# A change to a kernel

A Trainium2 kernel in raw Bass. Each change is traced through the code before it is run; then its result is given, and at the end why.

## The inputs

From the reference program:

~~~python
D_MODEL = 1024
BATCH = 1
SEQ = 512
DEPTH = 2
DEC_BATCH = 8
DEC_SEQ = 1
PAST_LEN = 1024
PAGE_SIZE = 128
ROPE_THETA = 10000.0
LN_EPS = 1e-5
NEG_INF = -1e30
ALPHA = (2 * DEPTH) ** 0.25
BETA = (8 * DEPTH) ** -0.25
N_EVEN = (DEPTH + 1) // 2
N_ODD = DEPTH // 2
WINDOW = 128
SWA_HEADS = 8
SWA_KV_HEADS = 2
SWA_HEAD_DIM = 64
SWA_GROUP = SWA_HEADS // SWA_KV_HEADS
RET_HEADS = 8
RET_DK = 64
RET_DV = 64
RET_CHUNK = 128
SWA_Q_W = SWA_HEADS * SWA_HEAD_DIM
SWA_KV_W = SWA_KV_HEADS * SWA_HEAD_DIM
RET_QK_W = RET_HEADS * RET_DK
RET_V_W = RET_HEADS * RET_DV
EVEN_SPLITS = (SWA_Q_W, SWA_KV_W, SWA_KV_W, RET_QK_W, RET_QK_W, RET_V_W, RET_V_W)
EVEN_IN_W = SWA_Q_W + 2 * SWA_KV_W + 2 * RET_QK_W + 2 * RET_V_W
EVEN_OUT_W = SWA_Q_W + RET_V_W
MLA_HEADS = 8
MLA_Q_RANK = 256
MLA_KV_RANK = 128
MLA_NOPE = 64
MLA_ROPE = 32
MLA_V = 64
MLA_IN_W = MLA_Q_RANK + MLA_KV_RANK + MLA_ROPE
MLA_ROW_W = MLA_KV_RANK + MLA_ROPE
Q_BLOCK = 128
N_MEM = 256
MEM_HEADS = 4
MOE_TOP_K = 2
~~~

The reference program's inputs, by name, type and shape:

~~~text
x_prompt: float32 [1, 512, 1024]
x_sample: float32 [8, 1, 1024]
mem_prompt: float32 [1, 256, 1024]
cache_swa_k: float32 [1, 8, 128, 2, 64]
cache_swa_v: float32 [1, 8, 128, 2, 64]
state_ret: float32 [1, 8, 8, 64, 64]
cache_mla: float32 [1, 80, 128, 160]
page_table: int32 [8, 8]
cache_mem_k: float32 [2, 8, 256, 4, 64]
cache_mem_v: float32 [2, 8, 256, 4, 64]
w_in_even: float32 [1, 1024, 2816]
swa_sink: float32 [1, 8]
ret_gn_g: float32 [1, 512]
ret_gn_b: float32 [1, 512]
w_out_even: float32 [1, 1024, 1024]
w_in_odd: float32 [1, 1024, 416]
mla_q_norm: float32 [1, 256]
mla_kv_norm: float32 [1, 128]
w_uq: float32 [1, 256, 768]
w_uk: float32 [1, 128, 8, 64]
w_uv: float32 [1, 128, 8, 64]
w_out_odd: float32 [1, 512, 1024]
w_mem_q: float32 [2, 1024, 256]
w_mem_k: float32 [2, 1024, 256]
w_mem_v: float32 [2, 1024, 256]
w_mem_o: float32 [2, 256, 1024]
moe_w_group: float32 [2, 1024, 4]
moe_b_group: float32 [2, 4]
moe_w_router: float32 [2, 1024, 16]
moe_b_router: float32 [2, 16]
moe_w_in: float32 [2, 16, 1024, 512]
moe_w_out: float32 [2, 16, 256, 1024]
ln_g: float32 [2, 3, 1024]
ln_b: float32 [2, 3, 1024]
~~~

## The kernel

This version passes the check below. Parts that the changes do not touch are left out, as marked.

~~~python
from contextlib import ExitStack
import numpy as np
import concourse.bass as bass
from concourse import mybir
F32 = mybir.dt.float32
I32 = mybir.dt.int32
U32 = mybir.dt.uint32
ALU = mybir.AluOpType
ACT = mybir.ActivationFunctionType
AX = mybir.AxisListType
P = 128
D = 1024
KD = D // P
SEQ = 512
DB = 8
T = SEQ + DB
HALF = T // 2
NT = 5
# ... lines 19 to 46 left out
def tile_cols(t):
    return slice(t * P, t * P + ROWS[t])
# ... lines 49 to 107 left out
    before = np.arange(NE)[None, :] < np.arange(NE)[:, None]
# ... lines 109 to 119 left out
MLA_BLOCKS = [(n, h, 2, 128 * (n + 1)) for n in range(4) for h in range(0, 8, 2)]
def sliding_steps(n):
    out = [("S", 0), ("S", 1), ("W", 0)]
    for i in range(n):
        out += [("T", i)] + ([("S", i + 2)] if i + 2 < n else []) + [("W", i + 1), ("O", i)]
    return out
def latent_steps(n):
    out = [("S", 0), ("S", 1)]
    for i in range(n):
        out += ([("S", i + 2)] if i + 2 < n else []) + [("T", i)] + ([("O", i - 1)] if i else [])
    return out + [("O", n - 1)]
# ... lines 131 to 135 left out
def keys(text):
    return [tuple(int(w) if w.isdigit() else w for w in word.split(".")) for word in text.split()]
MEM_PE = [keys("""y.0 skT y.1 sU.0 sU.1 y.2 sU.2 sU.3 retG.3 x.0 x.1 sO x.2 sOt y.3 retG.4 mq.0 mq.1 S.0 x.3 mq.2 S.1 T.0 S.2
                  mq.3 O.0 T.1 S.3 T.2 y.4 kc.0 O.1 T.3 kc.1 O.2 mo.0 x.4 mo.1 mq.4 mo.2 ms kc.2 kc.3 O.3 ms2 mo.3 mT xm.0 mO
                  xm.1 mo.4 xm.2 lg.0 lg.1 xm.3 lg.2 xm.4 lg.3 rt.0 rt.1 rt.2 rt.4 rt.3"""),
          keys("""y.0 y.1 x.0 y.2 x.1 y.3 x.2 y.4 mq.0 mq.1 x.3 S.0 S.1 mq.2 mq.3 T.0 S.2 O.0 T.1 mo.0 T.2 x.4 O.1 O.2 mq.4 S.3
                  mo.1 mo.2 kc.0 kc.1 T.3 O.3 ms kc.2 kc.3 ms2 mo.3 mT xm.0 xm.1 xm.2 mO mo.4 xm.3 lg.0 lg.1 lg.2 rt.0 rt.1 xm.4 lg.3
                  rt.2 rt.4 rt.3""")]
MEM_DVE = [keys("""st.0 n.0 st.1 su.0 su.1 n.1 su.2 st.2 su.3 xa.0 n.2 xa.1 so ga.1 xa.2 qz g.4 ga.2 ga.0 st.3 n.3 mx.0 ga.3 sc.0
                   xa.3 mx.1 mx.2 sc.1 sc.2 mx.3 sc.3 st.4 n.4 xa.4 sm.0 sm.1 sm.2 nm.0 nm.2 rm ga.4 nm.1 rsc sm.3 xm.0 nm.3 xm.1
                   sm.4 xm.2 nm.4 xm.3 xm.4"""),
           keys("""qz st.0 n.0 st.1 xa.0 n.1 ga.0 st.2 xa.1 n.2 ga.1 st.3 st.4 n.3 xa.2 n.4 ga.2 xa.3 mx.0 mx.1 ga.3 sc.0 sc.1
                   mx.2 sc.2 sm.0 xa.4 ga.4 nm.0 mx.3 sm.1 sc.3 sm.2 nm.1 nm.2 rm rsc sm.3 xm.1 nm.3 xm.0 xm.2 sm.4 xm.3 nm.4 xm.4""")]
MEM_ACT = [keys("""kst qs tg.3 xa.0 xa.1 xa.2 tg.4 qm.0 qm.1 ex.0 qm.2 xa.3 tc.0 ex.1 ex.2 qm.3 oc.0 tc.1 ex.3 tc.2 kc.0 oc.1 tc.3
                   kc.1 oc.2 xa.4 qm.4 qw kc.2 kc.3 oc.3 rex mT xm.0 mO xm.1 lc.0 lc.1 xm.2 xm.3 lc.2 xm.4 lc.3"""),
           keys("""xa.0 xa.1 qm.0 xa.2 qm.1 xa.3 ex.0 ex.1 qm.2 qm.3 tc.0 oc.0 ex.2 tc.1 tc.2 xa.4 oc.1 oc.2 qm.4 qw ex.3 kc.0
                   kc.1 tc.3 kc.2 kc.3 oc.3 rex mT xm.1 xm.0 mO xm.2 lc.0 lc.1 xm.3 lc.2 xm.4 lc.3""")]
MEM_POOL = keys("""vm.0 vm.1 vm.2 vm.3 st.0 st.1 st.2 g.4 st.3 st.4 sm.0 sm.1 sm.2 sm.3 sm.4""")
def memory_job(l, name, *rest):
    norm_of = {"y": ("y", 3 * l), "x": ("xT", 3 * l), "mo": ("y", 3 * l + 1), "xm": ("xT", 3 * l + 1), "kc": ("kcT", l), "ms": ("msS", l),
               "S": ("memS", l), "T": ("memT", l), "O": ("memO", l), "mT": ("msT", l), "mO": ("msO", l)}
# ... lines 157 to 160 left out
    return (*norm_of.get(name, (name, l)), *rest)
PAGE_PE = keys("""pcT.0 pcT.1 pcT.2 pcT.3 pcT.4 pS.0 pcT.5 row.0 pcT.6 pcT.7 pS.1 row.1 pT.0 pTn.0 pT.1 pTn.1 pO.0 pO.1 pOt""")
PAGE_ACT = keys("""pcT.1 pcT.3 pcT.5 pcT.6 exp.0 exp.1 pT.0 pTn.0 pT.1 pTn.1 pO.0 pO.1""")
PAGE_DVE = keys("""pcT.0 pcT.2 pcT.4 max.0 pcT.7 scale.0 max.1 scale.1""")
# ... lines 165 to 174 left out
    for b in range(BLOCKS_M):
        out += [("H", b + 1)] if b + 1 < BLOCKS_M else []
        out += [("T", b)]
        out += [("X", b + 2)] if b + 2 < BLOCKS_M else []
        out += [("Y", b)]
    return out
# ... lines 181 to 186 stand in the diff
LAST_ADDS = [(4, 0), (0, 0), (1, 0), (4, 1), (0, 1), (2, 0), (1, 1), (3, 0), (2, 1), (3, 1)]
LAST_DVE = [tuple(int(w) if w.isdigit() else w for w in word.split(".")) for word in
            "s.0 u.0 s.1 f.0 u.1 s.2 f.1 u.2 s.3 f.2 u.3 s.4 f.3 u.4 f.4".split()]
COMBINE_DVE = keys("""a.0 b.0 a.1 s.0 b.1 n.0 a.2 s.1 x.0 r.0 b.2 n.1 a.3 s.2 x.1 r.1 b.3 n.2 a.4 s.3 x.2 r.2 b.4 n.3 s.4 x.3 r.3 n.4 x.4 r.4""")
def psum_jobs():
    jobs = []
    jobs += [("xT", -1, t) for t in range(NT)]
    jobs += [("qa", j) for j in range(4)] + [("ka",), ("va",)]
    jobs += [("kaTok",), ("qr", 0)]
    for step, i in sliding_steps(len(SWA_BLOCKS)):
        jobs += SWA_WEAVE[i] if step == "W" else [("swa" + step, i)]
    jobs += SWA_SAMPLE
    for n in range(4):
        jobs += [("retS", n), ("retK", n)] + RET_WEAVE.get(("K", n), [])
        jobs += [("retO", n), ("retU", n)] + RET_WEAVE.get(("U", n), [])
        if n:
            jobs += [("retG", n - 1)]
    for l in range(DEPTH):
# ... lines 205 to 216 stand in the diff
        if l == 0:
            jobs += [("memF", 1, 0), ("memF", 1, 1), ("rank", 0), ("mkv", 1, 0), ("table", 0), ("mkv", 1, 1)]
        else:
            jobs += [("rank", 1), ("table", 1)]
        for s, b in block_order():
            jobs += [("moe" + s, l, b)] + ([("mkT", 1)] if (l, s, b) == (0, "H", 0) else [])
    jobs += [("cmb", t) for t in LAST_TILES]
    return jobs
def decoder_step(nc, io, outs):
# ... lines 226 to 230 left out
    W = []
# ... lines 232 to 243 left out
    for l in range(DEPTH):
# ... lines 245 to 248 left out
        else:
            piece(("uk",), io["w_uk"][0].rearrange("c h n -> c (h n)"), (512,), ("ukT",))
# ... lines 251 to 253 left out
            piece(("uq",), io["w_uq_split"].rearrange("(k p) n -> p k n", p=P), (2, 768), ("qrope", 4))
# ... lines 255 to 283 left out
        before = held.setdefault(slot, [])
# ... lines 285 to 288 left out
    with ExitStack() as ctx:
# ... lines 290 to 347 left out
        qrT = part(4, T)
# ... lines 349 to 359 left out
        S = part(4, 64)
# ... lines 361 to 442 left out
        q_lat = part(8, T)
# ... lines 444 to 446 left out
        qrT2 = part(2, T)
        qrS = decay[:, :, :].rearrange("p (a b) (c e) -> p a (b c) e", a=4, e=32)
        qlS = part(DB, 32)
        kvg = cosf[:, 0:P]
        qg = part(2)
        ukT = part(4, P)
# ... lines 453 to 484 left out
        spill_s = [{n: sem(f"spill{l}_{n}") for n in ("weights_in", "xs_in", "pe", "act", "dve", "y_out", "steps", "table_in", "table", "tokens")} for l in range(DEPTH)]
        n_stored = [0]
        def pair(key):
            return PS[:, J[key] % 4, :]
        def full(eng, key):
            n = J[key]
            eng.wait_ge(pair_full[n % 4], n // 4 + 1)
        def free(ins, key):
            ins.then_inc(pair_free[J[key] % 4], 1)
        def taken(eng, key):
            n = J[key]
            eng.wait_ge(pair_free[n % 4], n // 4 + 1)
# ... lines 497 to 651 left out
        def _(pool):
# ... lines 653 to 788 left out
            for n in range(1, 4):
                if n > 1:
                    full(pool, ("retO", n - 1))
                pool.tensor_tensor(qd, qrT[:, :, tile_cols(n)], qdec[:, :, :], ALU.mult).then_inc(s["qd_ready"], 1)
# ... lines 793 to 810 left out
            steps = {"vm": masked_values, "g": lambda n: power(st[0:8, 16:24]), "st": tile_power, "sm": tile_power}
# ... lines 812 to 842 left out
        def _(pe):
# ... lines 844 to 868 left out
            def attention_steps(kind, score, apply):
                blocks = BLOCKS[kind]
                base = A0[kind]
                def step_s(i):
                    key = att_key(kind, "S", i)
                    o = open_(key)
                    close(score(i, o, blocks[i]), key)
                def step_t(i):
                    key = att_key(kind, "T", i)
                    o = open_(key)
                    g, w = blocks[i][2:]
                    pe.wait_ge(s["probs_ready"], base + i + 1)
                    b = pbuf[:, (base + i) % 2, :].rearrange("p (g w) -> p g w", g=g)
                    for c in range(w // P):
                        for h in range(g):
                            col = (c * g + h) * P
                            mm = pe.transpose(o[:, col:col + P], b[:, h, c * P:c * P + P], ident[:, :])
                    close(mm, key)
                def step_o(i):
                    key = att_key(kind, "O", i)
                    o = open_(key)
                    taken(pe, att_key(kind, "T", i))
                    g, w = blocks[i][2:]
                    v = pT[:, (base + i) % 2, :].rearrange("p (c g q) -> p c g q", g=g, q=P)
                    close(apply(i, o, blocks[i], v), key)
                return {"S": step_s, "T": step_t, "O": step_o}
            def attention(kind, score, apply, order, between=None):
                steps = {**attention_steps(kind, score, apply), "W": between}
                for st_, i in order:
                    steps[st_](i)
# ... lines 899 to 980 left out
            def swa_score(i, o, blk):
                n, h0, g, w = blk
# ... lines 983 to 989 left out
            def swa_apply(i, o, blk, v):
                n, h0, g, w = blk
# ... lines 992 to 997 left out
            def between(n):
                for key in SWA_WEAVE[n]:
                    project(key)
# ... lines 1001 to 1047 left out
            steps = {"kwT": window_keys, "swS": window_scores, "swR": window_rows,
# ... lines 1049 to 1176 left out
            def memory_stage(l):
# ... lines 1178 to 1191 left out
                def score(i, o, blk):
# ... lines 1193 to 1200 left out
                def apply(i, o, blk, v):
# ... lines 1202 to 1278 left out
                steps = {**retention_tail, "y": project, "x": lambda t: transpose_x(3 * l, t), "mq": queries,
# ... lines 1280 to 1284 left out
            def experts(l):
# ... lines 1286 to 1379 left out
                steps = {"X": step_x, "H": step_h, "T": step_t, "Y": step_y}
                for st_, b in block_order():
                    steps[st_](b)
                    if (l, st_, b) == (0, "H", 0):
# ... lines 1384 to 1390 left out
                with pe.If(spill_count > 0):
# ... lines 1392 to 1402 left out
                    for j in range(SPILL):
# ... lines 1404 to 1416 left out
                        if l:
                            pe.wait_ge(sem_["act"], 3 * j + 3)
                            pe.wait_ge(sem_["dve"], per_dve * j + 6)
                            for t in range(NT):
                                if t == NT - 1:
                                    pe.wait_ge(sem_["dve"], per_dve * j + 7)
                                for h in range(2):
                                    mm = pe.matmul(PS[0:ROWS[t], t % 4, 512 * h:512 * h + 512], spill_hot[:, tile_cols(t)],
# ... lines 1425 to 1429 left out
            def held_blocks():
                pe.wait_ge(s["held_ready"], 2)
                for t in LAST_TILES:
# ... lines 1433 to 1435 left out
                    for i in range(2):
                        b = SCATTERED[1] + i
                        taken(pe, ("moeY", 1, b))
                        if t < NT - 1:
                            for h in range(2):
                                mm = pe.matmul(o[0:r, 512 * h:512 * h + 512], held_rows[:, i, tile_cols(t)],
                                               ybuf[:, b % 2, 512 * h:512 * h + 512], start=(i == 0), stop=(i == 1))
                        else:
                            for q in range(4):
                                mm = pe.matmul(o[32 * q:32 * q + r, 0:256], held_rows[:, i, tile_cols(t)],
                                               ybuf[:, b % 2, 256 * q:256 * q + 256], start=(i == 0), stop=(i == 1), **quarter(q))
                    close(mm, key)
            def latent_attention():
# ... lines 1449 to 1456 left out
                def oin(t):
# ... lines 1458 to 1460 left out
                    for c in range(2):
                        landed(pe, ("oin", c))
                        for k in range(4):
                            for q, cols in enumerate(LATENT_GROUPS if t == NT - 1 else [slice(0, 416)]):
                                mm = pe.matmul(o[32 * q:32 * q + ROWS[t], 0:cols.stop - cols.start], xT[:, 4 * c + k, tile_cols(t)],
                                               wview(("oin", c))[:, k, cols], start=(c == 0 and k == 0), stop=(c == 1 and k == 3), **quarter(q))
                    close(mm, key)
                def latent_keys():
                    key = ("ukT",)
# ... lines 1470 to 1475 left out
                def query_half(j, h):
                    key = ("qn", j)
# ... lines 1478 to 1485 left out
                steps = {"xT": transpose_x, "oin": oin, "oinT": oin_back, "ukT": latent_keys, "qn": lambda j: query_half(j, 0)}
                for key in LATENT_PE:
                    steps[key[0]](*key[1:])
# ... lines 1489 to 1492 left out
                def q_rope(t):
                    key = ("qrope", t)
                    o = open_(key)
                    for k in range(2):
                        mm = pe.matmul(o[0:ROWS[t], 0:256], cqT[:, k, tile_cols(t)], uq[:, k, 512:768],
                                       start=(k == 0), stop=(k == 1))
                    close(mm, key)
                def q_rope_back(t):
                    key = ("qrT", t)
                    o = open_(key)
                    pe.wait_ge(s["qrtok_ready"], t + 1)
                    if t < 4:
                        for c in range(2):
                            mm = pe.transpose(o[:, c * P:c * P + P], qr_tok[:, t % 2, c * P:c * P + P], ident[:, :])
                    else:
# ... lines 1508 to 1531 stand in the diff
                    for h in range(h0, h0 + g):
                        b, c = 32 * (h % 4), h // 4
                        mm = pe.matmul(o[:, h - h0, 0:w], qrT2[b:b + 32, c, n * P:n * P + P], krT4[b:b + 32, 0:w],
                                       start=False, stop=True, **({"tile_position": (b, 0)} if b == 96 else {}))
                    return mm
                def apply(i, o, blk, v):
                    n, h0, g, w = blk
# ... lines 1539 to 1545 stand in the diff
                    key = ("pkT", g)
                    o = open_(key)
                    for c in range(8):
                        mm = pe.transpose(o[:, c * P:c * P + P], natr[:, (8 * g + c) * P:(8 * g + c + 1) * P], ident[:, :])
                    close(mm, key)
                wide = lambda r0: {"tile_position": (0, 96)} if r0 == 96 else {}
                key = ("pN",)
                o = open_(key)
                for i in range(2):
                    pe.matmul(o[:, 512 * i:512 * i + 8], qlS[:, 4 * i:4 * i + 4, :].rearrange("p b h -> p (b h)"), ckvT[:, 512:520],
                              start=True, stop=False)
                    mm = pe.matmul(o[:, 512 * i:512 * i + 8], qrS[:, 0, 4 * i:4 * i + 4, :].rearrange("p b h -> p (b h)"),
# ... lines 1558 to 1565 left out
                def page_scores(i):
# ... lines 1567 to 1572 left out
                    for h in range(2):
                        for b in requests:
                            pe.matmul(pair(key)[rows_of(b), 512 * h:512 * h + 512], qlS[:, b, :], turned_pages[b][:, 512 * h:512 * h + 512],
                                      start=True, stop=False, skip_group_check=True, **wide(32 * (b % 4)))
                        for pg in range(4):
                            col = 512 * h + pg * P
                            for b in requests:
                                mm = pe.matmul(pair(key)[rows_of(b), col:col + P], qrS[:, pg, b, :], krp[:, 2 * b + h, :],
# ... lines 1581 to 1612 left out
                steps = {"pcT": page_latents, "pS": lambda i: open_(("pS", i)), "row": page_scores, "pT": page_probs,
                         "pTn": new_probs, "pO": page_outputs, "pOt": outputs_back}
                for key in PAGE_PE:
                    steps[key[0]](*key[1:])
# ... lines 1617 to 1632 left out
        CHUNKS += [(("qr", j), qrT[:, j, :]) for j in range(4)] + [(("kr", j), krT[:, j, :]) for j in range(4)]
        def halves(ap):
            if ap.shape[1] == 1024:
                return ap.rearrange("p (a b) -> p a b", a=2)[:, :, 0:HALF]
            return ap.rearrange("p (a b) -> p a b", a=2)
        def score_view(kind, i):
            g, w = BLOCKS[kind][i][2:]
            return pair(att_key(kind, "S", i)).rearrange("p (g w) -> p g w", g=g)[:, :, 0:w]
# ... lines 1641 to 1644 left out
        def raw_gate(what, i):
            flat = xT[:, :, :].rearrange("p k n -> p (k n)")
            if what == "g":
                return flat[:, 0:1024].rearrange("p (t n) -> p t n", t=4)
            return flat[0:8, 1024 + 256 * i:1280 + 256 * i]
        def gate_views(what, i):
            if what == "g":
# ... lines 1652 to 1654 left out
        def _(act):
            def copy(dst, src):
                return act.activation(dst, src, ACT.Copy)
            def take(key, dst, src):
                full(act, key)
                free(copy(dst, src(pair(key)) if callable(src) else src), key)
# ... lines 1661 to 1664 left out
            def take_xT(i, tiles=range(NT)):
                for t in tiles:
                    r = ROWS[t]
                    if i >= 0:
                        key = ("xT", i, t)
                        full(act, key)
                        dst, src = lambda k: xT[:, k, tile_cols(t)], lambda k: pair(key)[:, chunk_cols(k, r)]
                        gained(dst, src, i, range(SHARE - 1))
                        act.wait_ge(shared[t], i + 1)
                        free(gained(dst, src, i, range(SHARE - 1, SHARE)), key)
                        continue
                    take(("xT", i, t), xT[:, :, tile_cols(t)].rearrange("p (a k) q -> p a k q", a=2),
# ... lines 1677 to 1684 left out
            def take_memory(key):
                if key[0] == "memF":
                    l, m = key[1:]
                    take(key, memF[l][:, :, m * P:m * P + P], lambda o: o.rearrange("p (k q) -> p k q", k=KD))
                elif key[0] == "mkv":
                    l, m = key[1:]
                    full(act, key)
                    copy(mk[l][:, m, :], pair(key)[:, 0:256])
                    free(copy(mv[:, l, m, :], pair(key)[:, 512:768]), key)
                else:
                    take(key, mkT[:, key[1], :, :], lambda o: o[:, 0:512].rearrange("p (c q) -> p c q", c=2))
            def swap(i):
# ... lines 1697 to 1700 left out
                for q in range(4):
                    a, b = 32 * q, 32 * (q ^ 1)
                    ins = copy(halves(swapb[a:a + 32, i % 2, :]), halves(pair(key)[b:b + 32, :]))
# ... lines 1704 to 1707 left out
            for kv in range(2):
                ins = copy(kaD[64 - 64 * kv:128 - 64 * kv, kv, :], kaD[64 * kv:64 * kv + 64, kv, :])
# ... lines 1710 to 1712 left out
            copy(v_tok[:, 0:4, 0:P], pair(key)[:, 0:512].rearrange("p (t n) -> p t n", t=4))
            free(copy(v_tok[0:8, 4, 0:P], pair(key)[0:8, 512:640]), key)
            def take_projected(key):
# ... lines 1716 to 1719 left out
                elif key[0] == "vr":
                    i = key[1]
                    take(key, v_tok[:, 0:4, P + 256 * i:P + 256 * i + 256], lambda o: o.rearrange("p (t n) -> p t n", t=4))
# ... lines 1723 to 1726 left out
                else:
                    full(act, key)
                    for i in range(2):
                        copy(v_tok[0:8, 4, P + 256 * i:P + 256 * i + 256], pair(key)[32 * i:32 * i + 8, 0:256])
# ... lines 1731 to 1733 left out
            def between(n):
                for key in SWA_WEAVE[n]:
                    take_projected(key)
            key = ("kaTok",)
            full(act, key)
            copy(ka_tok[:, :], pair(key)[:, 0:P])
            free(copy(sRs[0:8, :], pair(key)[0:8, P:2 * P]), key)
            take_projected(("qr", 0))
            def attention_steps(kind):
                base = A0[kind]
                blocks = BLOCKS[kind]
                def exps(i):
                    n = base + i
                    g = blocks[i][2]
                    act.wait_ge(s["negmax_ready"], n + 1)
                    if kind == "swa":
                        act.activation(sinke[:, n % 2, :], sinke[:, n % 2, :], ACT.Exp)
                    for h in range(g):
                        ins = act.activation(prob_view(kind, i)[:, h, :], score_view(kind, i)[:, h, :], ACT.Exp,
                                             bias=negmax[:, n % 2, h:h + 1], scale=SCALE[kind],
                                             accum_out=rowsum[:, n % 2, h:h + 1])
                    free(ins, att_key(kind, "S", i))
                def probs_turned(i):
                    cols = blocks[i][2] * blocks[i][3]
                    take(att_key(kind, "T", i), pT[:, (base + i) % 2, 0:cols], lambda o: o[:, 0:cols])
                def outputs(i):
                    n, h0, g, w = blocks[i]
                    if kind == "mla":
                        take(att_key(kind, "O", i), ctxT[:, h0:h0 + g, tile_cols(n)],
                             lambda o: o[:, 0:g * P].rearrange("p (g q) -> p g q", g=g))
                    elif kind == "swa":
                        take(att_key(kind, "O", i), o_swa[h0 // 4][:, :, tile_cols(n)],
                             lambda o: o[:, 0:256].rearrange("p (c q) -> p c q", c=2))
                    else:
                        take(att_key(kind, "O", i), qmT[:, :, tile_cols(n)],
                             lambda o: o[:, 0:256].rearrange("p (c q) -> p c q", c=2))
                return exps, probs_turned, outputs
            def sliding_attention(between):
                exps, probs_turned, outputs = attention_steps("swa")
                n = len(SWA_BLOCKS)
                exps(0)
                exps(1)
                between(0)
                for i in range(n):
                    probs_turned(i)
                    if i + 2 < n:
# ... lines 1780 to 1786 stand in the diff
                for i in range(n):
                    if i + 1 < n:
                        exps(i + 1)
# ... lines 1790 to 1795 stand in the diff
                n_rows[0] += 1
                act.wait_ge(s["row_neg"], n_rows[0])
                if sink:
                    act.activation(st[0:count, 27:28], st[0:count, 27:28], ACT.Exp)
                act.activation(dst[0:count, 0:w], dst[0:count, 0:w], ACT.Exp, bias=st[0:count, 26:27], scale=scale,
                               accum_out=st[0:count, 28:29]).then_inc(s["row_exp"], 1)
            sliding_attention(between)
            for kv in range(2):
                for h in range(2):
                    copy(qas[64 * kv:64 * kv + 64, h::2, :], qaT[64 * h:64 * h + 64, 2 * kv:2 * kv + 2, 512:520])
            for key in SWA_SAMPLE_ACT:
# ... lines 1807 to 1810 left out
                elif key == ("raw",):
                    for i in range(2):
                        ins = copy(raw_gate("vgs", i), pair(("vgs",))[64 + 32 * i:72 + 32 * i, 0:256])
                    free(ins, ("vgs",))
                    take(("g", 1), raw_gate("g", 1), lambda o: o.rearrange("p (t n) -> p t n", t=4))
                elif key == ("kwT",):
                    take(key, pbuf[:, 0, :], lambda o: o)
                elif key == ("swS",):
                    take(key, sTs.rearrange("p (b k h) -> p k b h", b=8, k=2),
                         lambda o: o.rearrange("p (k n) -> p k n", k=2)[:, :, 0:32].rearrange("p k (b h) -> p k b h", b=8))
                elif key == ("swT",):
                    take(key, pTs_sw, lambda o: o[:, 0:64])
                elif key == ("swO",):
                    take(key, o_swa_s, lambda o: o[:, 0:32].rearrange("p (c b) -> p c b", c=4))
            def take_gated(n):
                r = ROWS[n]
                take(("retG", n), oT[:, 4:8, tile_cols(n)], lambda o: o[:, 0:4 * r].rearrange("p (c q) -> p c q", c=4))
            for n in range(4):
                for at_ in ("K", "U"):
                    for key in RET_WEAVE.get((at_, n), []):
# ... lines 1831 to 1833 left out
            def sample_keys():
# ... lines 1835 to 1837 left out
                free(ins, ("skT",))
            def state_queries():
                act.wait_ge(s["q_state_zero"], 1)
                for par in range(2):
                    rows_ = slice(64 * par, 64 * par + 64)
                    ins = copy(q_state[rows_, :, par:8:2], qrT[rows_, :, 512:520].rearrange("p c b -> p b c"))
                ins.then_inc(s["q_state_ready"], 1)
            def memory_stage(l):
                exps, probs_turned, outputs = attention_steps(f"mem{l}")
# ... lines 1847 to 1850 left out
                def queries(t):
                    r = ROWS[t]
                    take(("mq", l, t), qmT[:, :, tile_cols(t)], lambda o: o[:, 0:2 * r].rearrange("p (c q) -> p c q", c=2))
                def wide_queries():
                    taken(act, ("mq", l, 4))
                    act.wait_ge(s["q_wide_zero"], l + 1)
                    for h in range(4):
                        q = 64 * (h % 2)
                        ins = copy(q_wide[q:q + 64, h // 2, :, h], qmT[q:q + 64, h // 2, 512:520])
                    ins.then_inc(s["q_wide_ready"], 1)
                def row_exps():
# ... lines 1862 to 1867 left out
                    free(ins, key)
                steps = {"kst": sample_keys, "tg": take_gated, "qs": state_queries,
                         "xa": lambda t: take_xT(3 * l, range(t, t + 1)), "xm": lambda t: take_xT(3 * l + 1, range(t, t + 1)),
                         "qm": queries, "ex": exps, "tc": turned, "oc": outputs, "qw": wide_queries,
                         "kc": lambda g: take(("kcT", l, g), KcT[:, g % 2, :, :, :], lambda o: o.rearrange("p (a b c) -> p a b c", a=2, b=2)),
                         "rex": row_exps,
                         "mT": lambda: take(("msT", l), pTm, lambda o: o[:, 0:512].rearrange("p (i c r) -> p i c r", i=2, c=2)),
                         "mO": lambda: take(("msO", l), qmT[:, :, 512:520], lambda o: o[:, 0:16].rearrange("p (c b) -> p c b", c=2)),
                         "lc": lambda t: take(("lg", l, t), logitT[:, tile_cols(t)], lambda o: o[:, 0:ROWS[t]])}
                for key in MEM_ACT[l]:
                    steps[key[0]](*key[1:])
            def experts(l):
# ... lines 1880 to 1886 left out
                for v, name in enumerate(("dest", "gate")):
                    act.wait_ge(s[name + "_sums"], l + 1)
                    copy(table_rows[:, v, :], pair(("table", l))[:, 512 * v:512 * v + P]).then_inc(s[name + "_rows"], 1)
# ... lines 1890 to 1896 left out
                def step_x(b):
# ... lines 1898 to 1901 left out
                    free(gained_rows(pair(key), xsT[:, b % 2, :, :]), key)
# ... lines 1903 to 1908 left out
                def step_y(b):
# ... lines 1910 to 1915 left out
                    free(act.activation(ybuf[:, b % 2, :], pair(key), ACT.Copy, scale=slot_gate[:, b:b + 1]), key)
                steps = {"X": step_x, "H": step_h, "T": lambda b: None, "Y": step_y}
                for st_, b in block_order():
                    steps[st_](b)
                    if (l, st_, b) == (0, "H", 0):
# ... lines 1921 to 1937 left out
            def latent_attention():
                def back(t):
# ... lines 1940 to 1943 left out
                    for c in range(2):
                        act.activation(cqT[:, c, tile_cols(t)], o[:, c * P:c * P + r], ACT.Copy, scale=qg[:, c:c + 1])
                    copy(ckvT[:, tile_cols(t)], o[:, 2 * P:2 * P + r])
                    free(copy(krT4[:, tile_cols(t)], o[:, 3 * P:3 * P + r]), key)
# ... lines 1948 to 1967 left out
                    row_squares(2, t, t)
                steps = {"xT": turned, "oin": latent_squares, "oinT": back,
                         "ukT": lambda: take(("ukT",), ukT, lambda o: o[:, 0:512].rearrange("p (c q) -> p c q", c=4))}
                for key in LATENT_IN:
                    if key == ("oinT", 0):
                        act.wait_ge(s["odd_in"], 32)
# ... lines 1974 to 1993 stand in the diff
                    if b >= 6:
                        full(act, ("pS", 0))
                    take(("pcT", b), turned_pages[b], lambda o: o)
                def page_exps(i):
                    key = ("pS", i)
                    n_rows[0] += 1
                    act.wait_ge(s["row_neg"], n_rows[0])
                    v = srow[i]
                    act.activation(v[:, 1024:1032], v[:, 1024:1032], ACT.Exp, bias=st[:, 26:27], scale=SCALE["mla"], accum_out=st[:, 29:30])
                    free(act.activation(v[:, 0:1024], pair(key), ACT.Exp, bias=st[:, 26:27], scale=SCALE["mla"],
                                        accum_out=st[:, 28:29]), key)
                steps = {"pcT": page_latents, "exp": page_exps,
                         "pT": lambda i: take(("pT", i), pTp[:, i, :, :], lambda o: o.rearrange("p (g r) -> p g r", g=NPAGE)),
                         "pTn": lambda i: take(("pTn", i), pTn[0:8, i, :], lambda o: o[0:8, 0:P]),
                         "pO": lambda i: take(("pO", i), ctx_row[:, i, :], lambda o: o[:, 0:P])}
                for key in PAGE_ACT:
                    steps[key[0]](*key[1:])
                key = ("pOt",)
                full(act, key)
                for i in range(2):
                    ins = copy(ctxT[:, :, 512 + 4 * i:516 + 4 * i].rearrange("p h b -> p b h"),
                               pair(key)[:, i * P:i * P + P].rearrange("p (b h) -> p b h", b=4)[:, :, 0:8])
                free(ins, key)
                for j in range(4):
                    take(("uv", j), halves(oT[:, j, :]), halves)
# ... lines 2019 to 2031 left out
        def _(dve):
            steps = [0]
            def link(ins):
                ins.then_inc(s["vec_step"], 1)
                steps[0] += 1
                dve.wait_ge(s["vec_step"], steps[0])
            dve.wait_ge(s["rope_in"], 16 * 2)
            def rotate_keys(i, key):
                own = [(slice(64 * kv, 64 * kv + 64), kaD[64 * kv:64 * kv + 64, kv, :]) for kv in range(2)]
                for rows_, dst in own:
                    ins = dve.tensor_tensor(halves(dst), halves(pair(key)[rows_, :]), halves(cosf[rows_, :]), ALU.mult)
                free(ins, key)
# ... lines 2044 to 2047 left out
            def rotate_chunk(i):
# ... lines 2049 to 2054 left out
                d = halves(dst)
                free(dve.tensor_tensor(d, halves(pair(key)), halves(cosf[:, :]), ALU.mult), key)
                link(dve.tensor_tensor(swapb[:, i % 2, :], swapb[:, i % 2, :], sinf[:, :], ALU.mult))
                dve.tensor_tensor(dst, dst, swapb[:, i % 2, :], ALU.add).then_inc(s["rope_done"], 1)
            def gate(what, i):
                g, o = gate_views(what, i)
                dve.wait_ge(s["g_exp"], GATES.index((what, i)) + 1)
                link(dve.tensor_scalar(g, g, 1.0, None, ALU.add))
                link(dve.reciprocal(g, g))
                if (what, i) == ("g", 0):
                    free(dve.tensor_tensor(g, o, g, ALU.mult), ("g", 0))
                    taken(dve, ("g", 0))
                    return
                taken(dve, ("g", 1) if what == "g" else ("vgs",))
                link(dve.tensor_tensor(g, raw_gate(what, i), g, ALU.mult))
            def between(n):
                for key in SWA_WEAVE[n]:
                    if key[0] in ("qr", "kr"):
                        rotate_chunk((5 if key[0] == "qr" else 9) + key[1])
            for i in range(6):
                rotate_chunk(i)
            def attention_steps(kind):
                base = A0[kind]
                blocks = BLOCKS[kind]
                def maxima(i):
                    n = base + i
                    m = n % 2
                    t, h0, g, w = blocks[i]
                    full(dve, att_key(kind, "S", i))
                    v = score_view(kind, i)
                    if kind == "swa":
                        link(dve.tensor_tensor(v, v, band[:, 256 - w:256].unsqueeze(1).to_broadcast([P, g, w]), ALU.add))
                    if kind == "mla":
                        d = v[:, :, w - P:w]
                        link(dve.tensor_tensor(d, d, band[:, P:256].unsqueeze(1).to_broadcast([P, g, P]), ALU.add))
                    link(dve.tensor_reduce(rowmax[:, m, 0:g], v, AX.X, ALU.max))
                    if kind == "swa":
                        sk = sinkb[:, h0:h0 + g]
                        link(dve.scalar_tensor_tensor(rowmax[:, m, 0:g], rowmax[:, m, 0:g], SCALE[kind], sk, ALU.mult, ALU.max))
                        dve.tensor_scalar(negmax[:, m, 0:g], rowmax[:, m, 0:g], -1.0, None, ALU.mult)
                        dve.tensor_tensor(sinke[:, m, 0:g], sk, rowmax[:, m, 0:g], ALU.subtract).then_inc(s["negmax_ready"], 1)
                    else:
                        dve.tensor_scalar(negmax[:, m, 0:g], rowmax[:, m, 0:g], -SCALE[kind], None, ALU.mult
                                          ).then_inc(s["negmax_ready"], 1)
                def scale(i):
                    m = (base + i) % 2
                    g = blocks[i][2]
                    taken(dve, att_key(kind, "S", i))
                    rsum = rowsum[:, m, 0:g]
                    if kind == "swa":
                        link(dve.tensor_tensor(rsum, rsum, sinke[:, m, 0:g], ALU.add))
                    link(dve.reciprocal(rsum, rsum))
                    for h in range(g):
                        v = prob_view(kind, i)[:, h, :]
                        ins = dve.tensor_scalar(v, v, rowsum[:, m, h:h + 1], None, ALU.mult)
                    ins.then_inc(s["probs_ready"], 1)
                return maxima, scale
            def sliding_attention(between):
                maxima, scale = attention_steps("swa")
# ... lines 2114 to 2118 left out
                between(0)
                for i in range(n):
# ... lines 2121 to 2123 left out
                    between(i + 1)
            def latent_blocks(between):
                maxima, scale = attention_steps("mla")
                n = len(MLA_BLOCKS)
                maxima(0)
                for i in range(n):
                    if i + 1 < n:
                        maxima(i + 1)
                    scale(i)
                    between(i)
            n_rows = [0]
            def window_rows_softmax():
# ... lines 2136 to 2138 left out
                free(dve.tensor_copy(v, pair(key)[0:64, 0:P]), key)
# ... lines 2140 to 2162 left out
            sliding_attention(between)
# ... lines 2164 to 2171 left out
            def decayed_scores(n):
                full(dve, ("retS", n))
                free(dve.tensor_tensor(retP, pair(("retS", n)).rearrange("p (h q) -> p h q", h=8), decay[:, :, :], ALU.mult), ("retS", n))
            def decayed_keys(n):
                full(dve, ("retK", n))
                free(dve.tensor_tensor(kd.rearrange("p (h e) -> p h e", h=8), pair(("retK", n))[:, 0:512].rearrange("p (h e) -> p h e", h=8),
                                       small[:, 0:8].unsqueeze(2).to_broadcast([P, 8, 64]), ALU.mult), ("retK", n))
            def new_state(n):
# ... lines 2180 to 2182 left out
                if n == 0:
                    dve.tensor_copy(S[0:64, :, :], u[0:64, :, 0:64])
                    free(dve.tensor_copy(S[64:P, :, :], u[64:P, :, 64:P]), key)
                    return
                taken(dve, ("retU", n - 1))
                link(dve.tensor_tensor(S, S, small[:, 8:12].unsqueeze(2).to_broadcast([P, 4, 64]), ALU.mult))
                dve.tensor_tensor(S[0:64, :, :], u[0:64, :, 0:64], S[0:64, :, :], ALU.add)
                free(dve.tensor_tensor(S[64:P, :, :], u[64:P, :, 64:P], S[64:P, :, :], ALU.add), key)
# ... lines 2191 to 2313 left out
            def memory_stage(l):
# ... lines 2315 to 2330 left out
                steps = {"su": new_sample_state, "so": own_chunks, "g": sample_gated, "st": lambda t: tile_stats(3 * l, t), "n": lambda t: normalise(t, n_of[t]),
# ... lines 2332 to 2350 left out
            def combine_latents(after):
# ... lines 2352 to 2361 left out
                steps = {"a": lambda t: first_add(2, t), "b": lambda t: second_add(2, t), "s": spread, "n": finished,
# ... lines 2363 to 2365 left out
            def combine_last():
# ... lines 2367 to 2405 left out
                steps = {"s": summed, "u": centred_gain, "f": finished}
# ... lines 2407 to 2415 left out
            def router(l):
# ... lines 2417 to 2492 left out
                free(dve.tensor_reduce(totals, pair(key)[:, 512:512 + NT * NE].rearrange("p (t e) -> p e t", t=NT), AX.X, ALU.add), key)
# ... lines 2494 to 2509 left out
                free(dve.tensor_copy(slot_gate[:, 0:BLOCKS_M], pair(key)[:, 768:768 + BLOCKS_M]), key)
            def spilled_table(l):
                sem_ = spill_s[l]
                done = [0]
                def step(ins):
                    ins.then_inc(sem_["steps"], 1)
                    done[0] += 1
                    dve.wait_ge(sem_["steps"], done[0])
# ... lines 2518 to 2544 left out
            def experts(l):
# ... lines 2546 to 2551 left out
                def gate_block(b):
# ... lines 2553 to 2556 left out
                    free(gated_units(pair(key), ex[:, b % 2, :], gate_up[:, b % 2, :]), key)
                def features_back(b):
# ... lines 2559 to 2562 left out
                    free(dve.tensor_copy(actT[:, b % 2, :, :], pair(key)[:, 0:256].rearrange("p (c q) -> p c q", c=2)), key)
                def tokens_of(dst, j, signal):
                    for t in range(NT):
                        ins = dve.tensor_scalar(dst[:, tile_cols(t)], small[:, IOTA:IOTA + ROWS[t]], float(P * t), slot_token[:, j:j + 1],
# ... lines 2567 to 2607 left out
            def latent_attention():
                dve.memset(qlS, 0.0)
                dve.memset(qrS, 0.0).then_inc(s["qrS_zero"], 1)
                def rotate(t):
                    key = ("qrope", t)
                    r = ROWS[t]
                    full(dve, key)
                    if t:
                        dve.wait_ge(s["qrtok_ready"], t)
                    o = pair(key)[0:r, 0:256].rearrange("p (h e) -> p h e", h=8)
                    tab = rope_t[0:r, t, :].unsqueeze(1)
                    q = qr_tok[0:r, t % 2, :].rearrange("p (h e) -> p h e", h=8)
                    u = scratch[0:r, 0:256].rearrange("p (h e) -> p h e", h=8)
                    dve.tensor_tensor(q, o, tab[:, :, 0:32].to_broadcast([r, 8, 32]), ALU.mult)
                    dve.tensor_tensor(u[:, :, 0:16], o[:, :, 16:32], tab[:, :, 32:48].to_broadcast([r, 8, 16]), ALU.mult)
                    free(dve.tensor_tensor(u[:, :, 16:32], o[:, :, 0:16], tab[:, :, 48:64].to_broadcast([r, 8, 16]), ALU.mult), key)
                    taken(dve, key)
                    if t < 4:
                        dve.tensor_tensor(q, q, u, ALU.add).then_inc(s["qrtok_ready"], 1)
                    else:
                        link(dve.tensor_tensor(q, q, u, ALU.add))
                        dve.tensor_copy(qr_rep[0:8, :, :].rearrange("p h (a e) -> p h a e", a=4),
                                        q.unsqueeze(2).to_broadcast([8, 8, 4, 32])).then_inc(s["qrtok_ready"], 1)
                def take(key, dst, src):
                    full(dve, key)
# ... lines 2633 to 2644 stand in the diff
                        t, c = divmod(i - GAIN_BLOCKS, 2)
                        xt = x[0:ROWS[t], t, :]
                        ins = dve.tensor_tensor(xt, xt, lnb[0:ROWS[t], c, :], (ALU.mult, ALU.add)[c])
                        if c:
                            ins.then_inc(s["x_ready"], 1)
                        else:
                            link(ins)
                latent_blocks(gains)
# ... lines 2653 to 2657 left out
                free(ins, key)
                taken(dve, key)
                def page_maxima(i):
# ... lines 2661 to 2665 left out
                    dve.tensor_scalar(st[:, 26:27], st[:, 24:25], -SCALE["mla"], None, ALU.mult).then_inc(s["row_neg"], 1)
# ... lines 2667 to 2671 left out
                def page_latents(b):
                    if b >= 6:
                        full(dve, ("pS", 0))
                    take(("pcT", b), turned_pages[b], pair(("pcT", b)))
# ... lines 2676 to 2678 left out
            def project_latents(t):
                if t == 2:
                    dve.wait_ge(s["odd_in"], 32)
                for n in LATENT_ROWS.get(t, []):
# ... lines 2683 to 2728 left out
~~~

## The check

Each version is built for the chip and then run in the instruction-level simulator with its race detector on. The run must end, and the outputs must be finite and agree with the reference within bounds. A version can fail by a data race, a semaphore race, a deadlock, NaN or inf, wrong values, a read of memory that it has not written, or a refusal by the build. The simulator fills memory that was never written with NaN and refuses most reads of bytes that still belong to an earlier tile. The race detector takes semaphore waits and drains, with what follows from them, as order. Queue order serves between TensorE's matmuls and transposes, except in the row-tile case below; on another engine it does not order a compute instruction's write after an earlier compute instruction's read, whatever the distance. It also counts as data races, when nothing orders them, two engines on one PSUM bank and 32-partition quadrant, reads included; two matmuls from different row tiles of one tiling mode into one bank and quadrant; and two Pool instructions in which different Q7 cores both read or both write the same 16 partitions, the cores being counted from each operand's start partition. A wait on an engine's compute instruction covers its earlier compute instructions. Most reads of SBUF or PSUM bytes last written under another tensor's name are refused, padding included.

## Change 1, to the kernel above

~~~diff
--- before.py
+++ after.py
@@ -181,6 +181,12 @@
 LATENT_IN = [("xT", 2, 0), ("xT", 2, 1), ("oin", 0), ("xT", 2, 2), ("oin", 1), ("xT", 2, 3), ("oinT", 0), ("oin", 2),
              ("xT", 2, 4), ("oinT", 1), ("oin", 3), ("oinT", 2), ("oin", 4), ("ukT",), ("oinT", 3), ("oinT", 4)]
 LATENT_PE = [*LATENT_IN[:-2], ("qn", 0), ("oinT", 3), ("qn", 1), ("oinT", 4)]
+LATENT_QUERY = keys("qrope.0 ql.0 ql.1 qrope.1 ql.2 ql.3 qrT.0 ql.4 ql.5 qrope.2 qrT.1 ql.6 ql.7")
+LATENT_QUERY_DVE = keys("rot.0 ql.0 ql.2 rot.1 ql.4 rot.2 ql.6")
+LATENT_QUERY_ACT = keys("ql.1 ql.3 qrT.0 ql.5 qrT.1 ql.7")
+MLA_WEAVE = {("S", 1): [("qrope", 3)], ("S", 2): [("qrT", 2)], ("O", 0): [("qrope", 4)], ("O", 1): [("qrT", 3)], ("O", 3): [("qrT", 4)]}
+MLA_WEAVE_DVE = {0: 3, 2: 4}
+MLA_WEAVE_ACT = {1: 2, 3: 3, 5: 4}
 LATENT_GROUPS = [slice(0, P), slice(P, 2 * P), slice(2 * P, 3 * P), slice(3 * P, 416)]
 LATENT_ROWS = {2: [0], 3: [1], 4: [2, 3, 4]}
 LAST_TILES = [4, 0, 1, 2, 3]
@@ -205,12 +211,9 @@
         if l == 1:
             jobs += LATENT_PE
             jobs += [("qn", j) for j in (2, 3)]
-            jobs += [("qrope", 0)]
-            jobs += [("ql", h) for h in range(8)]
-            for t in range(NT):
-                jobs += ([("qrope", t)] if t else []) + ([("qrT", t - 1)] if t else [])
-            jobs += [("qrT", 4)]
-            jobs += [("mla" + s, i) for s, i in latent_steps(len(MLA_BLOCKS))]
+            jobs += LATENT_QUERY
+            for s, i in latent_steps(len(MLA_BLOCKS)):
+                jobs += [("mla" + s, i)] + MLA_WEAVE.get((s, i), [])
             jobs += [("pkT", 0), ("pkT", 1), ("pN",)] + [key for key in PAGE_PE if key[0] != "row"]
             jobs += [("uv", j) for j in range(4)]
         jobs += [memory_job(l, *key) for key in MEM_PE[l] if key[0] != "ms2" and (key[0] != "rt" or key == ("rt", 0))]
@@ -1508,24 +1511,24 @@
                         for h in range(8):
                             mm = pe.transpose(o[:, 8 * h:8 * h + 8], qr_rep[0:8, h, :], ident[0:8, 0:8])
                     close(mm, key)
-                q_rope(0)
-                taken(pe, ("ukT",))
-                taken(pe, ("qn", 2))
-                taken(pe, ("qn", 3))
-                for h in range(8):
+                def query_latents(h):
                     key = ("ql", h)
                     open_(key)
                     b, c = 64 * (h % 2), h // 2
                     close(by_feature(key, lambda k: ukT[b:b + 64, c, :], lambda k: qnT[b:b + 64, c, :], 1), key)
-                for t in range(1, NT):
-                    q_rope(t)
-                    q_rope_back(t - 1)
-                q_rope_back(4)
-                taken(pe, ("qrT", 4))
+                steps = {"qrope": q_rope, "qrT": q_rope_back, "ql": query_latents}
+                for key in LATENT_QUERY:
+                    if key == ("ql", 0):
+                        taken(pe, ("ukT",))
+                        taken(pe, ("qn", 2))
+                        taken(pe, ("qn", 3))
+                    steps[key[0]](*key[1:])
                 taken(pe, ("ql", 6))
                 taken(pe, ("ql", 7))
                 def score(i, o, blk):
                     n, h0, g, w = blk
+                    if h0 == 0:
+                        taken(pe, ("qrT", n))
                     o = o.rearrange("p (g w) -> p g w", g=g)
                     for h in range(h0, h0 + g):
                         pe.matmul(o[:, h - h0, 0:w], q_lat[:, h, n * P:n * P + P], ckvT[:, 0:w], start=True, stop=False)
@@ -1539,7 +1542,11 @@
                     for c in range(n + 1):
                         mm = pe.matmul(o[:, 0:g * P], rows[:, c, 0:P], v[:, c, :, :], start=(c == 0), stop=(c == n))
                     return mm
-                attention("mla", score, apply, latent_steps(len(MLA_BLOCKS)))
+                mla = attention_steps("mla", score, apply)
+                for st_, i in latent_steps(len(MLA_BLOCKS)):
+                    mla[st_](i)
+                    for key in MLA_WEAVE.get((st_, i), []):
+                        steps[key[0]](*key[1:])
                 for signal, count in (("pages_in", SP_REQUESTS), ("late_pages_in", DB - SP_REQUESTS)):
                     pe.wait_ge(s[signal], 16 * 2 * NPAGE * count)
                 for g in range(2):
@@ -1780,7 +1787,7 @@
                         exps(i + 2)
                     between(i + 1)
                     outputs(i)
-            def latent_blocks():
+            def latent_blocks(between):
                 exps, probs_turned, outputs = attention_steps("mla")
                 n = len(MLA_BLOCKS)
                 exps(0)
@@ -1790,6 +1797,7 @@
                     probs_turned(i)
                     if i:
                         outputs(i - 1)
+                    between(i)
                 outputs(n - 1)
             n_rows = [0]
             def row_exps(dst, count, w, scale, sink):
@@ -1974,20 +1982,25 @@
                     steps[key[0]](*key[1:])
                 for j in (1, 3):
                     take(("qn", j), halves(qnT[:, j, :]), halves)
-                for h in (1, 3, 5, 7):
-                    take(("ql", h), halves(q_lat[:, h, :]), halves)
-                for t in range(4):
-                    take(("qrT", t), qrT2[:, :, tile_cols(t)], lambda o: o[:, 0:256].rearrange("p (c q) -> p c q", c=2))
-                taken(act, ("ql", 6))
-                taken(act, ("ql", 7))
-                act.wait_ge(s["qrS_zero"], 1)
-                copy(qlS[:, :, 0:8], q_lat[:, :, 512:520].rearrange("p h b -> p b h"))
-                full(act, ("qrT", 4))
-                for q in range(4):
-                    ins = copy(qrS[32 * q:32 * q + 32, q, :, 0:8], pair(("qrT", 4))[32 * q:32 * q + 32, 0:64].rearrange("p (h b) -> p b h", h=8))
-                free(ins, ("qrT", 4))
+                def turned_queries(t):
+                    if t < 4:
+                        take(("qrT", t), qrT2[:, :, tile_cols(t)], lambda o: o[:, 0:256].rearrange("p (c q) -> p c q", c=2))
+                        return
+                    act.wait_ge(s["qrS_zero"], 1)
+                    full(act, ("qrT", 4))
+                    for q in range(4):
+                        ins = copy(qrS[32 * q:32 * q + 32, q, :, 0:8], pair(("qrT", 4))[32 * q:32 * q + 32, 0:64].rearrange("p (h b) -> p b h", h=8))
+                    free(ins, ("qrT", 4))
+                    taken(act, ("ql", 6))
+                    taken(act, ("ql", 7))
+                    copy(qlS[:, :, 0:8], q_lat[:, :, 512:520].rearrange("p h b -> p b h"))
+                for what, n in LATENT_QUERY_ACT:
+                    if what == "qrT":
+                        turned_queries(n)
+                    else:
+                        take(("ql", n), halves(q_lat[:, n, :]), halves)
                 act.wait_ge(s["moe_done"], 1)
-                latent_blocks()
+                latent_blocks(lambda i: turned_queries(MLA_WEAVE_ACT[i]) if i in MLA_WEAVE_ACT else None)
                 for g in range(2):
                     take(("pkT", g), krp[:, 8 * g:8 * g + 8, :], lambda o: o.rearrange("p (c q) -> p c q", c=8))
                 def page_latents(b):
@@ -2633,12 +2646,14 @@
                     free(dve.tensor_copy(dst, src), key)
                 for j in (0, 2):
                     take(("qn", j), halves(qnT[:, j, :]), halves(pair(("qn", j))))
-                rotate(0)
-                for h in (0, 2, 4, 6):
-                    take(("ql", h), halves(q_lat[:, h, :]), halves(pair(("ql", h))))
-                for t in range(1, NT):
-                    rotate(t)
+                for what, n in LATENT_QUERY_DVE:
+                    if what == "rot":
+                        rotate(n)
+                    else:
+                        take(("ql", n), halves(q_lat[:, n, :]), halves(pair(("ql", n))))
                 def gains(i):
+                    if i in MLA_WEAVE_DVE:
+                        rotate(MLA_WEAVE_DVE[i])
                     if i == GAIN_BLOCKS:
                         dve.wait_ge(s["ln_in"], 32 * 3)
                     if i >= GAIN_BLOCKS:
~~~

### Trace

1. The hunks in order.
 - Constants: LATENT_QUERY (PE), LATENT_QUERY_DVE, LATENT_QUERY_ACT, MLA_WEAVE and its DVE and ACT maps.
 - `psum_jobs`: the order of qrope, ql, qrT and mla jobs, hence the slot J % 4 and the counts of `pair_full`/`pair_free`.
 - PE: the query part follows LATENT_QUERY; `taken(pe, ("qrT", 4))` goes and `taken(pe, ("qrT", n))` arrives in `score`; the mla loop is interleaved.
 - ACT: `latent_blocks` takes `between`; `turned_queries` copies to qrT2, qrS, qlS.
 - DVE: rot/ql interleaved, rotates 3 and 4 inside `gains`.

2. Job list against PE order. Jobs append `LATENT_QUERY`, then for each mla step its key and the weave. PE runs LATENT_QUERY, then `mla[st_](i)` and the same weave. Both call `latent_steps(16)`: MLA_BLOCKS has 4 x 4 = 16 blocks. The orders agree, all five qrope, five qrT and eight ql appear once: qrope 0,1,2 then 3,4; qrT 0,1 then 2,3,4; ql 0..7. Closed.

3. The interleaved step order is S0 S1 qrope3 S2 qrT2 T0 S3 T1 O0 qrope4 S4 T2 O1 qrT3 S5 T3 O2 S6 T4 O3 qrT4 S7 T5 O4 and so on. Blocks 0-3 are n=0, 4-7 n=1, 8-11 n=2, 12-15 n=3. `score` waits for qrT n at h0 == 0: blocks 0, 4, 8, 12 need qrT0, 1, 2, 3. The keys are opened well before: qrT2 before S8, qrT3 before S12. The `h0 == 0` wait covers later heads of the same n.

4. Slots relative to qrope.0 = 0: qrope0 0, ql0 1, ql1 2, qrope1 3, ql2 4, ql3 5, qrT0 6, ql4 7, ql5 8, qrope2 9, qrT1 10, ql6 11, ql7 12, S0 13, S1 14, qrope3 15, S2 16, qrT2 17, T0 18, S3 19, T1 20, O0 21, qrope4 22, S4 23, T2 24, O1 25, qrT3 26, S5 27, T3 28, O2 29, S6 30, T4 31, O3 32, qrT4 33, S7 34. `open_` is left out, but presumably waits for the freeing of job n-4; a `taken(key)` waits for `pair_free >= n // 4 + 1`. Each job frees once, as before.

5. Could the wait cycles deadlock in the query part? DVE: rot0, ql0, ql2, rot1, ql4, rot2, ql6. ACT: ql1, ql3, qrT0, ql5, qrT1, ql7. PE at ql2 (4) needs qrope0 freed by rot0; ql3 (5) needs ql0 (DVE second); qrT0 (6) needs ql1 (ACT) and `qrtok_ready` 1 (rot0); ql4 (7) needs qrope1 freed by rot1, which follows DVE ql2 (4, issued). rot1 waits `qrtok_ready >= 1`, met by rot0. ql5 (8) needs ql2; qrope2 (9) needs ql3; qrT1 (10) needs qrT0 and `qrtok_ready` 2; ql6 (11) needs ql4, after rot1; ql7 (12) needs ql5, ACT after qrT0. S0 (13) needs qrope2, rot2 after ql4. No cycle.

6. Does rot2 overwrite qr_tok slot 0 while the qrT0 transposes read it? `qr_tok[..., t % 2, :]`, and rotate(2) prints `if t: dve.wait_ge(s["qrtok_ready"], t)`, which orders only DVE's own adds. The order against PE's read is given by `full(dve, ("qrope", 2))`: PE closes qrope2 (9) after qrT0 (6). In LATENT_QUERY qrT.0 precedes qrope.2; the wait on qrope2's matmul covers earlier PE instructions, so qrT0's reads are done. For rotate(3) writing slot 1, read by qrT1 (10): qrope3 (15) comes after. For rotate(4) writing slot 0, read by qrT2 (17): qrope4 (22) comes after. All three close.

7. The scratch `u` in rotate: rewritten by rotate t after rotate t-1's final add read it; `qrtok_ready >= t` waits for that add. Is scratch used by anything DVE between? The `maxima`, `scale` and `gains` code prints no scratch. ACT uses no scratch in the printed mla code. Closed. qr_rep is read by qrT4 under `qrtok_ready` 5; rotate(4) signals on the tensor_copy, the fifth increment.

8. DVE in mla: `latent_blocks`: maxima(0); i: maxima(i+1), scale(i), between(i). i=0: maxima1, scale0, rotate3; i=1: maxima2, scale1; i=2: maxima3, scale2, rotate4. PE at S2 (16) needs job 12 (ql7) freed; qrope3 (15) needs qrT... job 11 ql6. qrT2 (17) needs S0 (13) freed by ACT exps(0), and `qrtok_ready` 4? `t + 1` = 3, by rot2. T0 (18) needs S1 (14) freed by exps(1), which needs maxima(1), and probs from scale0. S3 (19) needs qrope3 (15) freed by rotate3, after scale0, which needs S0 freed: met. T1 (20) needs S2 (16) freed by exps(2), and probs_ready scale1.

9. ACT: exps0; i=0: exps1, turned0; i=1: exps2, probs_turned1, outputs0, between(1)=qrT2; i=2: exps3, T2, O1; i=3: exps4, T3, O2, qrT3; i=5: exps6, T5, O4, qrT4. O0 (21) needs qrT2 (17) freed, by ACT at the end of i=1, after outputs(0). ACT's outputs(0) takes O0: `full(act, O0)`. PE cannot open O0 until job 17 is freed, if `open_` waits for n-4 to be free. That would be a cycle: ACT in i=1 does exps2, T1, outputs0 (waits O0), then qrT2; PE at O0 (slot of 21 = slot of 17) waits for qrT2 freed.

10. Is the offset sound? Recounting the job list: S0 13, S1 14, qrope3 15, S2 16, qrT2 17, then `latent_steps` for i=0: ("S", 2) then ("T", 0), no O. For i=1: S3, T1, O0. So T0 18, S3 19, T1 20, O0 21. 21 - 17 = 4 exactly. `pair(key)` is `PS[:, J[key] % 4, :]`, so O0 and qrT2 share one pair of banks whatever the start of the count.

11. Does ACT's order hold? The diff context shows `probs_turned(i)`, `if i: outputs(i - 1)`, `between(i)`; MLA_WEAVE_ACT = {1: 2, ...} gives qrT2 after outputs(0) at i=1. `outputs` for mla calls `take(att_key(kind, "O", i), ...)`, whose `full(act, key)` waits for `pair_full[slot] >= n // 4 + 1`, i.e. for PE's close of O0. The qrT2 close gives one count less in the same slot. So ACT waits for O0. `turned_queries` is the sole consumer of qrT2; no DVE take exists for it.

12. Does PE really wait before O0? `step_o` calls `open_(key)` first; its body is left out. `taken` and `free` with `pair_free[J % 4]` counted by jobs fit only a reuse wait on the job four earlier. Were there no such wait, O0 would overwrite qrT2's pair before ACT copies it, giving wrong queries instead. With the wait, PE stops at O0, ACT at outputs(0), DVE later at maxima(4) for S4 (23). Nothing releases them.

13. Other places: qrope4 (22) needs T0 (18), taken by ACT at i=0. qrT3 (26) needs qrope4 freed by rotate4. qrT3 at slot 26: job 30 is S6, and ACT frees qrT3 at i=3 after O2 (29), so no similar cycle. qrT4 (33) is freed at i=5 after O4; its follower 37 comes from S7 34, T5 35, O4 36, then S8 37: no cycle there.

14. The forecast is a hang: PE awaits qrT2's release while ACT awaits O0 ahead of it, on every schedule. The reuse wait in the unprinted `open_` is the one inferred link.

Verdict before the run: it deadlocks (chance of passing: 6 in 100).

### Result

The version deadlocked.

~~~text
DeadlockException: Deadlock detected!
simulate(): machine quiescent with 17 timeline(s) still parked — deadlock:
  Core 0: PE waits for ACT, ACT waits for PE.
  The program has branches, so an instruction said to be still to come may never run.
  Core 0: PE is stuck at I-6531 (EventSemaphore, just before kernel.py:1543): pair_free0 (Sem177) is 57 and must be >= 58. ACT I-10362 (Activation, kernel.py:1664) would add 1, but ACT is stuck at it; 44 more instructions would add to it.
  Core 0: ACT is stuck at I-10362 (Activation, kernel.py:1664): pair_full0 (Sem173) is 58 and must be >= 59. PE I-6532 (Matmult, kernel.py:1543) would add 1, but comes 1 instructi
~~~

## Trying a fix

Steps 9 to 12 found it: PE's `pair_free0` (57, needs 58) is O0 awaiting qrT2's release; ACT's `pair_full0` (58, needs 59) is outputs(0), queued first by `MLA_WEAVE_ACT`. ACT must take qrT2 at index 0; qrT3 and qrT4 lack this cycle. The message is cut.

~~~diff
--- before.py
+++ after.py
@@ -187,5 +187,5 @@
 MLA_WEAVE = {("S", 1): [("qrope", 3)], ("S", 2): [("qrT", 2)], ("O", 0): [("qrope", 4)], ("O", 1): [("qrT", 3)], ("O", 3): [("qrT", 4)]}
 MLA_WEAVE_DVE = {0: 3, 2: 4}
-MLA_WEAVE_ACT = {1: 2, 3: 3, 5: 4}
+MLA_WEAVE_ACT = {0: 2, 3: 3, 5: 4}
 LATENT_GROUPS = [slice(0, P), slice(P, 2 * P), slice(2 * P, 3 * P), slice(3 * P, 416)]
 LATENT_ROWS = {2: [0], 3: [1], 4: [2, 3, 4]}
~~~

ACT now runs exps(1), T0, qrT2, then exps(2), T1 and O0. PE closes qrT2 before T0, so job 17 is freed before job 21 needs its pair, and no job or count changes. The later takes qrT3 (26, before 30) and qrT4 (33, before 37) recount clean. The remaining risk is a race that the hang hid, in a buffer shared by the moved rotations and left-out lines. Chance of passing: 85 in 100.

The patched version passed the check.

The run confirms that taking qrT.2 in trip 0 clears the deadlock and that nothing fails behind it; the patched version was not run on a chip. The patch cures the fault by reordering ACT alone. It adds no wait and gives up no part of the weave. The takes of qrT.3 and qrT.4 in trips 3 and 5 ran as the change wrote them, so no other place needs mending.

## Why change 1 failed

The deciding rule comes from the code and the message: `pair(key)` is `PS[:, J[key] % 4, :]`, and PE waits for the pair's release before the job four later. So the consumer must free a pair before it waits for anything that depends on that job or on PE's work after it. Before the change every qrT job preceded the first mla job, and ACT took them all before `latent_blocks()`.

The semaphore waits are in the program, and the Trainium skill's page on debugging hangs lists an unsatisfiable set of semaphore waits as a hang cause, so a chip would hang too (not run).

The trace in hindsight. The forecast before the run of change 1 was right, by the true cause. Steps 9 to 11 decided it and hold.

Step 12 is false in "DVE later at maxima(4) for S4 (23)". DVE's trip 2 is maxima(3), scale(2), then `rotate(4)`, which waits for qrope.4 at 22, behind the stuck O.0; S.3 and `exps(2)` are already done. So DVE parks in `rotate(4)` (likely; the message does not name DVE).

The slot count, recounted, holds. Step 12's remark on `open_` rested on left-out lines. The message settles it: the wait on `pair_free0` exists. The patched version keeps step 6's orders and shows no second fault. It also keeps ACT's takes of qrT.3 and qrT.4 in trips 3 and 5, so its run bears out step 13's finding of no further cycle.

To carry over. When jobs are woven into a ring of four PSUM pairs, check for each woven job that its consumer frees it before that same engine waits for the job four places later, for a job after that one, or for another engine's work that depends on either.
